# A change to a kernel

A Trainium2 kernel in raw Bass. Each change is traced through the code before it is run; then its result is given, and at the end why.

## The inputs

From the reference program:

~~~python
D_MODEL = 2048
BATCH = 1
SEQ = 256
DEPTH = 2
N_A_LAYERS = DEPTH // 2
N_B_LAYERS = DEPTH - N_A_LAYERS
S5_WIDTH = D_MODEL
S5_GROUP = 16
S5_GROUPS = S5_WIDTH // S5_GROUP
S5_STATE = 64
DT_MIN = 1e-3
DT_MAX = 1e-1
FOX_HEAD_DIM = 128
FOX_HEADS = D_MODEL // FOX_HEAD_DIM
FOX_WIDTH = FOX_HEADS * FOX_HEAD_DIM
Q_BLOCK = 128
RMS_EPS = 1e-6
NEG_INF = -1e30
F32 = jnp.float32
CHUNK = 64
EPS = 1e-6
NEG_INF_2 = -1e30
ROPE_BASE = 10000.0
RET_HEADS = 8
RET_DK = 128
RET_DV = 256
RET_QK_W = RET_HEADS * RET_DK
RET_V_W = RET_HEADS * RET_DV
MLA_HEADS = 16
MLA_Q_RANK = 512
MLA_KV_RANK = 512
MLA_NOPE = 128
MLA_ROPE = 64
MLA_DV = 128
MLA_V_W = MLA_HEADS * MLA_DV
N_BRANCH = 2
IN_SPLITS = (RET_QK_W, RET_QK_W, RET_V_W, RET_V_W, MLA_Q_RANK, MLA_KV_RANK, MLA_ROPE, MLA_V_W, N_BRANCH * D_MODEL)
D_IN = 2 * RET_QK_W + 2 * RET_V_W + MLA_Q_RANK + MLA_KV_RANK + MLA_ROPE + MLA_V_W + N_BRANCH * D_MODEL
_drawn_inputs = setup_inputs
def setup_inputs(seed=0):
    out = dict(first_inputs(seed))
    for name, value in second_inputs(seed + 1).items():
        if name != "x":
            out[name + "_2"] = value
    return out
def setup_inputs(seed=0):
    import zlib
    import numpy as np
    out = dict(_drawn_inputs(seed))
    spreads = {}
    factors = {'s5_a_re': 8.0,
     's5_b_glu': 8.0,
     'kv_norm': 3.648,
     'b_mod_2': 8.0,
     'g_norm_2': 8.0,
     'g_cq_2': 8.0,
     'g_ckv_2': 8.0,
     'w_uq_2': 5.787,
     'g_final_2': 2.82}
    for name, (base, spread) in spreads.items():
        noise = np.random.default_rng([zlib.crc32(name.encode()), seed]).standard_normal(out[name].shape)
        drawn = base * np.exp(spread * noise) if base else spread * noise
        out[name] = __import__('jax').numpy.asarray(drawn.astype(out[name].dtype))
    for name, factor in factors.items():
        out[name] = (out[name] * factor).astype(out[name].dtype)
    return out
~~~

## The kernel

This version passes the check below. Parts that the changes do not touch are left out, as marked.

~~~python
from contextlib import ExitStack
import math
import numpy as np
import concourse.bass as bass
from concourse import mybir
F32 = mybir.dt.float32
F32R = mybir.dt.float32r
I32 = mybir.dt.int32
ALU = mybir.AluOpType
ACT = mybir.ActivationFunctionType
AXX = mybir.AxisListType.X
P = 128
T = 256
D = 2048
KT = D // P
# ... lines 16 to 19 left out
TB = 64
NTB = T // TB
# ... lines 22 to 28 left out
MODW = 1024
MOD_STEPS = KT
# ... lines 31 to 49 left out
JOBS, NBLOCKS = plan()
MOD_JOBS = [(None, n) for n in ("glu", "s5out", "k", "v", "q", "foxz")] + \
# ... lines 52 to 54 left out
VEC_AT = {n: KT * i for i, n in enumerate(VECS)}
# ... lines 56 to 66 left out
GELU_IN, GELU_CUBE = math.sqrt(2 / math.pi), 0.044715
NORMS = [("pre0", 4, D), ("post0", KT, D), ("mid", 4, D), ("post1", KT, D), ("pre_l0", 4, D), ("cq0", 1, 512), ("ckv0", 1, 512),
         ("pre_l1", KT, D), ("cq1", 1, 512), ("ckv1", 1, 512), ("final", KT, D)]
SPLITS = [("pre0", 4), ("gelu", 4), ("s5gated", 4), ("kv", 4), ("pre1", 4), ("foxgated", 4)] + \
         [(f"{n}{l}", g) for l in range(2) for n, g in
          (("pre_l", 4), ("cq", 1), ("ckv", 1), ("mlagated", 4), ("retgated", 4), ("merged", 4))]
def running(pairs):
    out, n = {}, 0
    for name, k in pairs:
        out[name] = n
        n += k
    return out
# ... lines 79 to 85 stand in the diff
ROPE_L = 8 + 1 + 2 * MLA_G
def hybrid_program(nc, x_t, wstream, modstream, vecs, s5_adt, s5_b, s5_c, fox_bf, positions,
                   eye, rope_inv, rope_swap, masks, decay, out, stop=None):
    K = 1024
    BASE, TOP = 16512, 229344
    nblocks = NBLOCKS if stop is None else STOP_BLOCKS[stop]
    with ExitStack() as ctx:
        used = [BASE]
        def at(name, shape, dt, off):
            assert off + 4 * int(np.prod(shape[1:])) <= TOP, (name, off)
            return nc.alloc_sbuf_tensor_at(name, shape, dt, offset=off)
# ... lines 97 to 101 left out
        o_h, o_xs = take(16 * K), take(32 * K)
        o_raw, o_hi, o_lo = take(RAW * 8 * K), take(SPL * 8 * K), take(SPL * 8 * K)
        o_mod, o_macc = take(2 * 4 * K), take(4 * K)
        o_w = [take(16 * K) for _ in range(3)]
        o_cr, o_stg = take(16 * K), take(8 * K)
        h = at("h", [P, KT, T], F32, o_h)
        xs = at("xs", [P, KT, 2, T], F32R, o_xs)
        raw = [at(f"raw{i}", [P, BW], F32, o_raw + i * 8 * K) for i in range(RAW)]
        whi = [at(f"whi{i}", [P, BW], F32R, o_hi + i * 8 * K) for i in range(SPL)]
        wlo = [at(f"wlo{i}", [P, BW], F32R, o_lo + i * 8 * K) for i in range(SPL)]
        modw = [at(f"modw{i}", [P, MODW], F32, o_mod + i * 4 * K) for i in range(2)]
        modacc = at("modacc", [P, MODW], F32, o_macc)
        w1, w2, w3 = (at(f"w{i + 1}", [P, KT, T], F32, o_w[i]) for i in range(3))
# ... lines 115 to 119 left out
        trig = at("trig", [P, 2, 2, T], F32, take(4 * K))
        acctmp = at("acctmp", [P, 2, T], F32, take(2 * K))
        vec = at("vec", [P, NVEC], F32, take(4 * NVEC))
        modv = [at(f"modv{l}", [P, 48], F32, take(192)) for l in range(2)]
        cact = at("cact", [P, KT], F32, take(64))
        gsc = at("gsc", [P, KT], F32, take(64))
        rstd = at("rstd", [P, T], F32, take(K))
        krope = at("krope", [P, T], F32, take(K))
# ... lines 128 to 130 left out
        state = [at(f"state{i}", [P, 2, PAIRS, TB], F32, o) for i, o in enumerate((o_hi, o_xs))]
        s5bd = [at(f"s5bd{i}", [P, PAIRS, 2 * GC], F32, o_xs + i * 8 * K) for i in range(2)]
        s5tmp = [at(f"s5tmp{i}", [P, PAIRS, GC], F32, o_xs + 16 * K + i * 4 * K) for i in range(2)]
        s5braw = at("s5braw", [P, 2, PAIRS, GC], F32, o_w[0])
        s5craw = at("s5craw", [P, 2, PAIRS, GC], F32, o_w[0] + 8 * K)
        bt = [at(f"bt{i}", [P, KT, P], F32, o_w[2] + i * 8 * K) for i in range(2)]
        ct = [at(f"ct{i}", [P, PAIRS, 2 * GC], F32, o_cr + i * 8 * K) for i in range(2)]
        adt = at("adt", [P, 3, PAIRS], F32, o_xs + 24 * K)
        sm = [at(f"sm{i}", [P, PAIRS], F32, o_xs + 25 * K + i * 256) for i in range(12)]
        abar_same = at("abar_same", [P, 2, PAIRS], F32, o_mod)
        abar_cross = at("abar_cross", [P, 2, PAIRS], F32, o_mod + 512)
        hsame = at("hsame", [P, 2, PAIRS], F32, o_mod + K)
# ... lines 143 to 148 stand in the diff
        smx = at("smx", [P, 2, 384], F32, o_stg)
        ptx = at("ptx", [P, 2, 384], F32, o_stg + 3 * K)
        vtx = at("vtx", [P, 2, T], F32, o_stg + 6 * K)
        rvt = at("rvt", [P, 2, 2, T], F32, o_stg + 3 * K)
        cqr = at("cqr", [P, 4, T], F32, o_cr)
        ckr = at("ckr", [P, 4, T], F32, o_cr + 4 * K)
        cqs = at("cqs", [P, 4, 2, T], F32R, o_h)
        cks = at("cks", [P, 4, 2, T], F32R, o_h + 8 * K)
        qkv_b = at("qkv_b", [P, 12, T], F32, o_cr)
        stg_tiles = at("stg_tiles", [P, 8, T], F32, o_stg)
        zsig = at("zsig", [P, 4, T], F32, o_cr + 6 * K)
        angs = [at(f"angs{i}", [P, T], F32, o_stg + i * K) for i in range(4)]
        posi = at("posi", [P, T], I32, o_stg + 7 * K)
# ... lines 162 to 166 left out
        def sem(name):
            if name not in sems:
                sems[name] = ctx.enter_context(nc.semaphore(name))
            return sems[name]
        raw_loaded = [sem(f"raw_loaded{i}") for i in range(RAW)]
        mod_loaded = [sem(f"mod_loaded{i}") for i in range(2)]
        (w_hi_done, w_lo_done, acc_done, acc_low_copied, acc_summed, mod_acc, mod_reduced, mod_added,
         x_staged, x_hi_done, x_lo_done, sq_done, sq_used, ms_ready, ms_rooted, rstd_ready, params_loaded,
         s5_loaded, rope_swapped, rope_done) = map(sem, (
             "w_hi_done", "w_lo_done", "acc_done", "acc_low_copied", "acc_summed", "mod_acc", "mod_reduced",
             "mod_added", "x_staged", "x_hi_done", "x_lo_done", "sq_done", "sq_used", "ms_ready", "ms_rooted",
# ... lines 178 to 182 left out
        def tile(buf, i):
            if isinstance(i, int):
                return buf[:, i, :]
            return buf[:, bass.ds(i, 1), :].rearrange("p a t -> p (a t)")
        def group(buf):
            return lambda g: buf[:, 4 * g:4 * g + 4, :]
        def vcol(name):
            return lambda i: vec[:, VEC_AT[name] + i:VEC_AT[name] + i + 1]
        def stg_half(g):
            return stg[:, g % 2, :, :]
        def head_tile(g, t):
            if g % 2 == 0:
                return w1[:, t, :]
            return qkv_b[:, t, :] if t < 12 else w1[:, t + 2, :]
        def linked(eng, name):
            s, n = sem(name), [0]
            def link(ins):
                n[0] += 1
                ins.then_inc(s, 1)
                eng.wait_ge(s, n[0])
            return link
        def blocks_of(eng, key, block, side=None, fresh=False):
            b0, _, nb, _ = JOBS[key]
# ... lines 206 to 216 left out
            with eng.Fori(1 if first else 0, nb // 4 - final) as i:
# ... lines 218 to 222 left out
        def tiles_of(key, j, s):
            b0, t0, nb, per = JOBS[key]
            if per == 1:
                return [(j + t0, s + t0, j, 0)]
            before = sum(per[:s])
            return [(t0 + before + q, t0 + before + q, before + q, q) for q in range(per[s])]
        def split_ahead(key, j):
            b0, _, nb, _ = JOBS[key]
# ... lines 231 to 236 stand in the diff
        def _(sp):
            sp.dma_start(h[:, :, :], x_t).then_inc(sem("x_loaded"), 16)
            for dst, src in ((vec[:, :], vecs), (ident[:, :], eye), (swaps[:, :, :], rope_swap), (invf[:, :], rope_inv),
                             (bfv[:, :], fox_bf)):
                sp.dma_start(dst, src).then_inc(params_loaded, 16)
            for dst, src in ((adt[:, :, :], s5_adt), (s5braw[:, :, :, :], s5_b), (s5craw[:, :, :, :], s5_c)):
                sp.dma_start(dst, src).then_inc(s5_loaded, 16)
            for n in range(RAW):
                sp.dma_start(raw[n][:, :], wstream[n]).then_inc(raw_loaded[n], 16)
            whole = nblocks // RAW
            with sp.Fori(1, whole) as i:
                for s in range(RAW):
                    sp.wait_ge(w_lo_done, i * RAW + (s - RAW + 1))
                    sp.dma_start(raw[s][:, :], wstream[bass.ds(i * RAW + s, 1), :, :].rearrange("a p n -> (a p) n")
                                 ).then_inc(raw_loaded[s], 16)
            for n in range(whole * RAW, nblocks):
                sp.wait_ge(w_lo_done, n - RAW + 1)
                sp.dma_start(raw[n % RAW][:, :], wstream[n]).then_inc(raw_loaded[n % RAW], 16)
            if stop is None:
                sp.wait_ge(sem("result_ready"), 1)
                sp.dma_start(out, w1[:, :, :]).then_inc(sem("result_stored"), 16)
                sp.wait_ge(sem("result_stored"), 16)
        @block.gpsimd
        def _(pool):
            pool.memset(part[:, :], 1.0 / 256).then_inc(sem("ones_set"), 1)
            pool.memset(ones_1[:, :], 1.0).then_inc(sem("ones_set"), 1)
            if stop == "uz":
                return
            pool.wait_ge(acc_summed, JOBS[(None, "glu")][1])
# ... lines 266 to 275 stand in the diff
            nchunks = len(MOD_JOBS) if stop is None else STOP_CHUNKS[stop]
            for c in range(nchunks):
                if c == 0:
                    load(0, 0)
                    load(1, 1)
                with pool.Fori(1 if c == 0 else 0, MOD_STEPS // 2) as i:
                    for s in range(2):
                        pool.wait_ge(mod_acc, i * 2 + (s + (MOD_STEPS + 1) * c))
                        load(i * 2 + (s + MOD_STEPS * c), s)
        @block.scalar
        def _(act):
# ... lines 287 to 291 left out
            def project(key, side=None):
                b0 = JOBS[key][0]
                def one(j, s):
                    for t, par, _, _ in tiles_of(key, j, s):
# ... lines 296 to 302 left out
            def square_tile(name, buf, ready, n0):
                def side(j):
# ... lines 305 to 307 left out
                    act.activation(stg_tiles[:, j % 8, :], buf[:, j, :], ACT.Square).then_inc(sq_done, 1)
                return side
            def squares(name, src, staging):
                for g in range(NSQUARES[name]):
                    if g >= 2:
                        act.wait_ge(sq_used, SQ_BEFORE[name] + g - 1)
                    act.activation(staging(g), src(g), ACT.Square).then_inc(sq_done, 1)
# ... lines 315 to 317 left out
            def split_x(name, src, dst, tiles):
                if tiles:
                    act.wait_ge(acc_done, tiles)
                for g in range(SPLIT_GROUPS[name]):
                    if name in STAGED_BEFORE:
                        act.wait_ge(x_staged, STAGED_BEFORE[name] + g + 1)
# ... lines 324 to 328 left out
            def attend_slot(a0, k, heads):
                if k + 1 < heads:
                    i, a = k + 1, a0 + k + 1
                    act.wait_ge(sem("att_max"), a + 1)
                    for n, (lo, hi) in enumerate(((0, 128), (128, 384))):
# ... lines 334 to 351 left out
            act.activation(cact[:, :], vec[:, VEC_AT["c"]:VEC_AT["c"] + KT], ACT.Sigmoid).then_inc(sem("c_sigmoid"), 1)
# ... lines 353 to 362 left out
            squares("pre0", group(h), stg_half)
            root("pre0")
            act.wait_ge(sem("b_turned"), 8)
            split_x("pre0", stg_half, xs, 0)
            if stop == "norm0":
                return
            project((None, "u"))
            project((None, "z"))
# ... lines 371 to 376 stand in the diff
                if b:
                    act.wait_ge(sem("s5_scanned"), 4 * TB * (b - 1) + 4)
                for c in range(16):
                    half, r, j = c // 8, c // 4 % 2, c % 4
# ... lines 381 to 386 stand in the diff
                split_hi(32, 32)
# ... lines 388 to 402 stand in the diff
            act.wait_ge(sem("y_done"), 4 * NTB)
            act.dma_start(mask[:, :, :], masks).then_inc(sem("masks_loaded"), 16)
            project((None, "glu"))
            act.wait_ge(acc_summed, JOBS[(None, "s5out")][1])
            for i in range(KT):
                last = act.activation(w3[:, i, :], w3[:, i, :], ACT.Sigmoid, bias=vcol("b_glu")(i))
                if i % 4 == 3:
                    last.then_inc(sem("glu_gate"), 1)
            for g in range(4):
                if g >= 2:
                    act.wait_ge(x_staged, STAGED_BEFORE["s5gated"] + g - 1)
                act.activation(stg_half(g), group(w2)(g), ACT.Sigmoid).then_inc(sem("z_gate"), 1)
            split_x("s5gated", group(w1), xs, JOBS[(None, "s5out")][1])
            project((None, "s5out"), side=square_tile("post0", w3, acc_summed, JOBS[(None, "s5out")][1]))
            root("post0")
            for g in range(4):
# ... lines 419 to 421 left out
                act.activation(stg_half(g), group(h)(g), ACT.Square).then_inc(sq_done, 1)
            root("mid")
            split_x("kv", stg_half, xs, JOBS[(None, "k")][1])
# ... lines 425 to 429 left out
            split_x("pre1", stg_half, xs, JOBS[(None, "q")][1])
            def forget(j):
                if j == 0:
                    act.wait_ge(sem("forget_in"), 1)
                    link(act.activation(fcum[0:FOX_H, 1, :], fcum[0:FOX_H, 0, :], ACT.Abs))
                    act.activation(fcum[0:FOX_H, 1, :], fcum[0:FOX_H, 1, :], ACT.Exp, scale=-1.0).then_inc(sem("forget_exp"), 1)
# ... lines 436 to 440 left out
            for g in range(4):
                act.activation(group(w3)(g), group(w3)(g), ACT.Copy, scale=FOX_SCALE).then_inc(sem("q_scaled"), 1)
            attend_slot(0, -1, FOX_H)
            def z_gate(g):
# ... lines 445 to 447 left out
                act.activation(zsig[:, :, :], group(w1)(g), ACT.Sigmoid).then_inc(sem("silu_gate"), 1)
# ... lines 449 to 456 left out
            for g in range(4):
                act.wait_ge(sem("silu_used"), g + 1)
                act.activation(xs[:, 4 * g:4 * g + 4, 0, :], group(w3)(g), ACT.Copy).then_inc(x_hi_done, 1)
            project((None, "foxout"), side=square_tile("post1", w1, acc_summed, JOBS[(None, "foxout")][1]))
# ... lines 461 to 463 left out
            for l in range(2):
                silu0, gates0 = 4 + 8 * l, 8 * l
                if l == 0:
# ... lines 467 to 473 left out
                    squares("pre_l0", group(h), stg_half)
# ... lines 475 to 477 left out
                split_x(f"pre_l{l}", stg_half, xs, JOBS[(l, "rq")][1])
# ... lines 479 to 490 left out
                def norm_side(j):
                    g = j // 4
                    if j % 4 == 0:
                        act.wait_ge(sem("gn_centred"), 4 * l + g + 1)
                        act.activation(stg_half(0), group(w2)(g), ACT.Square).then_inc(sem("gn_squared"), 1)
# ... lines 496 to 498 left out
                    if j % 4 == 2:
                        act.activation(group(w3)(g), group(w3)(g), ACT.Sigmoid).then_inc(sem("ga_gate"), 1)
                    if j == 15:
                        act.wait_ge(sem("ga_gate"), 4 * l + 4)
                        act.dma_start(away["ga_gate"], w3[:, :, :]).then_inc(sem("ga_away"), 16)
                act.wait_ge(acc_summed, JOBS[(l, "rg")][1])
                project((l, "rg"), side=norm_side)
                def silu_side(j):
# ... lines 507 to 511 left out
                    act.activation(stg_half(j), group(w1)(j), ACT.Sigmoid).then_inc(sem("silu_gate"), 1)
                project((l, "cq"), side=silu_side)
                def cq_side(j):
                    if j == 0:
                        act.wait_ge(sem("silu_used"), silu0 + 4)
                        act.dma_start(away["gated_retention"], w2[:, :, :]).then_inc(sem("gated_away"), 16)
                    if j == 1:
                        squares(f"cq{l}", lambda g: cqr[:, :, :], lambda g: stg_half(0))
# ... lines 520 to 525 left out
                def mg_side(j):
                    if j == 0:
                        squares(f"ckv{l}", lambda g: ckr[:, :, :], lambda g: stg_half(0))
# ... lines 529 to 531 left out
                    if j % 4 == 3:
# ... lines 533 to 536 left out
                        act.activation(stg_half(g), group(w2)(g), ACT.Sigmoid).then_inc(sem("silu_gate"), 1)
# ... lines 538 to 546 left out
                for g in range(4):
                    act.wait_ge(sem("att_stored"), a0 + 4 * g + 4)
                    act.activation(xs[:, 4 * g:4 * g + 4, 0, :], group(w2)(g), ACT.Copy).then_inc(x_hi_done, 1)
                def back_side(j):
                    if j < 4:
                        act.activation(group(w3)(j), group(w3)(j), ACT.Sigmoid).then_inc(sem("gb_gate"), 1)
                    if j == 0:
                        act.wait_ge(sem("gated_away"), 16 * (l + 1))
                        act.wait_ge(x_lo_done, SPLIT_BEFORE[f"mlagated{l}"] + 4)
                        act.dma_start(w2[:, :, :], away["gated_retention"]).then_inc(sem("gated_back"), 16)
# ... lines 557 to 560 left out
                split_x(f"retgated{l}", group(w2), xs, JOBS[(l, "retproj")][1])
                def ga_side(j):
                    if j == 4:
                        act.wait_ge(sem("mla_weighed"), 4 * (l + 1))
                        act.dma_start(w3[:, :, :], away["ga_gate"]).then_inc(sem("ga_back"), 16)
                project((l, "retproj"), side=ga_side)
                split_x(f"merged{l}", group(w1), xs, JOBS[(l, "out")][1])
# ... lines 568 to 574 left out
        def _(dve):
            link = linked(dve, "dve_step")
            def split_lo(n, s):
                dve.wait_ge(w_hi_done, n + 1)
                dve.tensor_tensor(out=wlo[s % SPL][:, :], in0=raw[s % RAW][:, :], in1=whi[s % SPL][:, :].bitcast(F32),
                                  op=ALU.subtract).then_inc(w_lo_done, 1)
            def project(key, dest, rows=P, side=None):
                b0 = JOBS[key][0]
                mod = MOD_JOBS.index(key) if key in MOD_JOBS else None
                if mod is not None:
                    if mod:
# ... lines 586 to 603 stand in the diff
                    l, c = divmod(mod, MOD_CHUNKS)
                    b = VEC_AT[f"b_mod{l}"] + 8 * c
                    dve.tensor_tensor(out=modv[l][:, 8 * c:8 * c + 8], in0=bank[5][:, 0:8], in1=vec[:, b:b + 8],
                                      op=ALU.add).then_inc(mod_added, 1)
                    dve.wait_ge(mod_added, mod + 1)
            def rms(name):
                dve.wait_ge(sq_used, SQ_BEFORE[name] + NSQUARES[name])
                dve.tensor_scalar(rstd[:, :], bank[0][:, 0:T], 256 / OVER[name], EPS, ALU.mult, ALU.add
# ... lines 612 to 620 left out
            def norm_split(name, src, scale, shift=None, staged=stg_half, dst=xs):
                n, g0 = SPLIT_GROUPS[name], SPLIT_BEFORE[name]
                for g in range(n + 1):
                    if g < n:
                        if g >= 2:
                            dve.wait_ge(x_lo_done, g0 + g - 1)
                        for k in range(4):
                            ins = dve.scalar_tensor_tensor(out=staged(g)[:, k, :], in0=src[:, 4 * g + k, :], scalar=scale(4 * g + k),
                                                           in1=rstd[:, :], op0=ALU.mult, op1=ALU.mult)
                            if shift is not None:
                                ins.then_inc(sem("norm_scaled"), 1)
                                normed[0] += 1
                        if shift is not None:
                            for k in range(4):
                                dve.wait_ge(sem("norm_scaled"), normed[0] - 3 + k)
                                ins = dve.tensor_scalar(staged(g)[:, k, :], staged(g)[:, k, :], shift(4 * g + k), None, ALU.add)
                        ins.then_inc(x_staged, 1)
                    if g >= 1:
                        split_x(name, staged, dst, g - 1)
            def add_normed(src, scale, total):
                for i in range(KT):
                    dve.scalar_tensor_tensor(out=src[:, i, :], in0=src[:, i, :], scalar=scale(i), in1=rstd[:, :],
                                             op0=ALU.mult, op1=ALU.mult).then_inc(sem("post_scaled"), 1)
                for g in range(4):
                    dve.wait_ge(sem("post_scaled"), KT * total + 4 * g + 4)
                    dve.tensor_tensor(out=group(h)(g), in0=group(h)(g), in1=group(src)(g), op=ALU.add
                                      ).then_inc(sem("residual"), 1)
                dve.wait_ge(sem("residual"), 4 * total + 4)
            def reduce_angle(dst, src, k, quarter):
                link(dve.tensor_scalar(k, src, 1 / (2 * math.pi), 0.25 if quarter else 0.0, ALU.mult, ALU.add))
                link(dve.tensor_scalar(k, k, MAGIC, None, ALU.add))
                link(dve.tensor_scalar(k, k, MAGIC, None, ALU.subtract))
                link(dve.scalar_tensor_tensor(out=dst, in0=k, scalar=-TWO_PI_1, in1=src, op0=ALU.mult, op1=ALU.add))
                link(dve.scalar_tensor_tensor(out=dst, in0=k, scalar=-TWO_PI_2, in1=dst, op0=ALU.mult, op1=ALU.add))
                link(dve.scalar_tensor_tensor(out=dst, in0=k, scalar=-TWO_PI_3, in1=dst, op0=ALU.mult, op1=ALU.add))
                if quarter:
                    link(dve.tensor_scalar(dst, dst, math.pi / 2, None, ALU.add))
                return dve.tensor_scalar(dst, dst, PI, -PI, ALU.min, ALU.max)
            def tt(out_, a, b, op):
                return dve.tensor_tensor(out=out_, in0=a, in1=b, op=op)
            def rope(u, swapped, x, tmp, kind, n):
# ... lines 662 to 665 left out
                tt(x, x, tmp, ALU.add).then_inc(rope_done, 1)
            def attend_slot(a0, k, heads, scale, kind, finish):
                if k + 1 < heads:
# ... lines 669 to 672 left out
                    link(dve.scalar_tensor_tensor(out=smx[:, i % 2, :], in0=bank[i % 2][:, 0:384], scalar=scale,
                                                  in1=mask[:, kind, :], op0=ALU.mult, op1=ALU.add))
# ... lines 675 to 709 left out
            link(tt(S[7], S[7], S[8], ALU.add))
# ... lines 711 to 713 left out
            link(tt(S[8], S[8], S[9], ALU.add))
# ... lines 715 to 721 left out
            for r, (x, y, op) in enumerate(((0, 1, ALU.subtract), (1, 0, ALU.add))):
# ... lines 723 to 733 left out
            tt(cact[:, :], cact[:, :], vec[:, VEC_AT["c"]:VEC_AT["c"] + KT], ALU.mult).then_inc(sem("cact_ready"), 1)
            if stop == "prep":
                return
            split_lo(0, 0)
            split_lo(1, 1)
            rms("pre0")
            norm_split("pre0", h, vcol("norm_pre0"))
            if stop == "norm0":
                return
            project((None, "u"), lambda j: tile(w1, j))
            project((None, "z"), lambda j: tile(w2, j))
# ... lines 745 to 754 stand in the diff
                    if n0:
                        dve.wait_ge(scanned, n0)
                    tt(hsame[:, :, :], abar_same[:, :, :], prev, ALU.mult).then_inc(scanned, 1)
                    tt(hcross[:, :, :], abar_cross[:, :, :], prev[:, ::-1, :], ALU.mult).then_inc(scanned, 1)
                    dve.wait_ge(scanned, n0 + 1)
                    tt(hsame[:, :, :], hsame[:, :, :], now, ALU.add).then_inc(scanned, 1)
                    dve.wait_ge(scanned, n0 + 3)
                    tt(now, hsame[:, :, :], hcross[:, :, :], ALU.add).then_inc(scanned, 1)
            def y_out(b):
                if b:
                    dve.wait_ge(sem("s5_out"), 2 * b)
                ub = w1[:, :, b * TB:(b + 1) * TB]
                tt(ytmp[:, :, :], ub, over(vec[:, VEC_AT["s5_d"]:VEC_AT["s5_d"] + KT], TB), ALU.mult).then_inc(sem("y_skip"), 1)
                dve.wait_ge(sem("y_skip"), b + 1)
                dve.wait_ge(sem("y_done"), 4 * (b + 1))
                for half in range(2):
                    ks = slice(8 * half, 8 * half + 8)
# ... lines 772 to 797 stand in the diff
            dve.wait_ge(sem("cact_ready"), 1)
            project((None, "glu"), lambda j: tile(w3, j))
            for g in range(4):
                dve.wait_ge(sem("glu_gate"), g + 1)
                link(tt(group(w1)(g), group(w1)(g), group(w3)(g), ALU.mult))
                link(tt(group(w1)(g), group(w1)(g), group(w2)(g), ALU.mult))
                dve.wait_ge(sem("z_gate"), g + 1)
                tt(group(w1)(g), group(w1)(g), stg_half(g), ALU.mult).then_inc(x_staged, 1)
            for g in range(4):
                dve.wait_ge(x_staged, STAGED_BEFORE["s5gated"] + g + 1)
                split_x("s5gated", group(w1), xs, g)
            project((None, "s5out"), lambda j: tile(w3, j))
            rms("post0")
            add_normed(w3, vcol("norm_post0"), 0)
# ... lines 812 to 817 left out
            project((None, "k"), lambda j: tile(w1, j))
            project((None, "v"), lambda j: tile(w2, j))
            project((None, "f"), lambda j: krope[0:FOX_H, :], rows=FOX_H)
            F = [fcum[0:FOX_H, i, :] for i in range(5)]
            def forget(j):
                if j == 0:
                    dve.tensor_scalar(F[0], krope[0:FOX_H, :], bfv[:, :], None, ALU.add).then_inc(sem("forget_in"), 1)
                    dve.wait_ge(sem("forget_exp"), 1)
                    dve.tensor_scalar(F[1], F[1], 1.0, None, ALU.add).then_inc(sem("forget_1p"), 1)
                if j == 1:
# ... lines 828 to 830 left out
                    link(dve.tensor_tensor_scan(out=F[2], data0=F[3], data1=F[0], initial=0.0, op0=ALU.mult, op1=ALU.add))
                    dve.tensor_scalar(F[4], F[2], -1.0, None, ALU.mult).then_inc(sem("cum_ready"), 1)
            norm_split("pre1", h, vcol("norm_pre1"))
            project((None, "q"), lambda j: tile(w3, j), side=forget)
# ... lines 835 to 839 left out
            def fox_slot(k):
                attend_slot(0, k, FOX_H, 1.0, 0, lambda i, o: dve.tensor_copy(w3[:, i, :], o))
            def z_mul(g):
                dve.wait_ge(sem("att_stored"), 4 * g + 4)
                silu_mul(0, g, group(w1)(g), zsig[:, :, :], group(w3)(g))
# ... lines 845 to 849 left out
            project((None, "foxz"), lambda j: tile(w1, j), side=fox_side)
# ... lines 851 to 853 left out
            for g in range(4):
                dve.wait_ge(sem("silu_used"), g + 1)
                split_x("foxgated", group(w3), xs, g)
            project((None, "foxout"), lambda j: tile(w1, j))
            rms("post1")
            add_normed(w1, vcol("norm_post1"), 1)
            if stop == "fox":
                return
            for l in range(2):
# ... lines 863 to 871 left out
                link(dve.tensor_scalar(gsc[:, :], mv[:, KT:2 * KT], 1.0, None, ALU.add))
# ... lines 873 to 875 left out
                project((l, "rq"), lambda j: tile(w1, j))
                project((l, "rk"), lambda j: tile(w1, j + RET_H))
                def rope_side(j):
                    if j == 1:
                        dve.wait_ge(sem("trig_ready"), 2)
                    if j % 2:
                        u = j // 2
                        rope(ROPE_L * l + u, bank[u % 4][:, :], w1[:, 2 * u:2 * u + 2, :], stg[:, u % 2, 0:2, :], 0, 2)
                project((l, "rv"), lambda j: tile(w2, j), side=rope_side)
                def ret_side(j):
# ... lines 886 to 898 left out
                    if i >= 0:
                        dve.wait_ge(sem("ret_out"), RET_H * l + i + 1)
                        dve.tensor_copy(w2[:, 2 * i:2 * i + 2, :], bank[4 + i % 2][:, :].rearrange("p (a t) -> p a t", a=2)
                                        ).then_inc(sem("ret_stored"), 1)
                project((l, "ga"), lambda j: tile(w3, j), side=ret_side)
                pair = lambda ap: ap.rearrange("p (a b) t -> p a b t", a=2)
                vst = stg[:, 1, 0:2, :]
                def norm_side(j):
                    g = j // 4
                    n = 4 * l + g + 1
                    if j % 4 == 0:
                        dve.wait_ge(sem("gn_mean"), n)
                        mean = bank[0][:, :].rearrange("p (a b t) -> p a b t", a=2, b=1).to_broadcast([P, 2, 2, T])
                        tt(pair(group(w2)(g)), pair(group(w2)(g)), mean, ALU.subtract).then_inc(sem("gn_centred"), 1)
                    if j % 4 == 1:
                        dve.wait_ge(sem("gn_var"), n)
                        dve.tensor_scalar(vst, bank[1][:, :].rearrange("p (a t) -> p a t", a=2), EPS, None, ALU.add
                                          ).then_inc(sem("gn_eps"), 1)
                    if j % 4 == 2:
# ... lines 918 to 920 left out
                        tt(pair(group(w2)(g)), pair(group(w2)(g)), vb, ALU.mult).then_inc(sem("gn_normed"), 1)
                project((l, "rg"), lambda j: tile(w1, j), side=norm_side)
                dve.wait_ge(sem("gn_normed"), 4 * l + 4)
                project((l, "cq"), lambda j: tile(cqr, j),
                        side=lambda j: silu_mul(silu0, j, group(w1)(j), stg_half(j), group(w2)(j)))
# ... lines 926 to 930 left out
                def mg_side(j):
# ... lines 932 to 936 left out
                    if j % 4 == 3:
                        g = j // 4
                        dve.wait_ge(sem("silu_gate"), silu0 + 4 + g + 1)
                        tt(group(w2)(g), group(w2)(g), stg_half(g), ALU.mult).then_inc(sem("silu_used"), 1)
                dve.wait_ge(sem("gated_away"), 16 * (l + 1))
                project((l, "mg"), lambda j: tile(w2, j), side=mg_side)
                dve.wait_ge(sem("silu_used"), silu0 + 8)
                a0 = FOX_H + MLA_H * l
                def mla_slot(k):
                    attend_slot(a0, k, MLA_H, MLA_SCALE, 1, lambda i, o: tt(w2[:, i, :], w2[:, i, :], o, ALU.mult))
                for g in range(MLA_G):
# ... lines 948 to 956 left out
                    project((l, f"gb{g}"), lambda j: w3[:, HG * g + j, :], side=lambda j: mla_slot(HG * g + j - 1))
# ... lines 958 to 960 left out
                for g in range(4):
                    split_x(f"mlagated{l}", group(w2), xs, g)
                project((l, "mlaproj"), lambda j: tile(w1, j))
                dve.wait_ge(sem("gated_back"), 16 * (l + 1))
                for g in range(4):
                    split_x(f"retgated{l}", group(w2), xs, g)
                dve.wait_ge(acc_summed, JOBS[(l, "retproj")][1])
                def merge_side(j):
                    if j < 4:
                        dve.wait_ge(sem("gb_gate"), 4 * l + j + 1)
                        tt(group(w1)(j), group(w1)(j), group(w3)(j), ALU.mult).then_inc(sem("mla_weighed"), 1)
# ... lines 972 to 974 left out
                    if j >= 8:
# ... lines 976 to 978 left out
                        link(tt(two(w3), two(w3), two(w2), ALU.mult))
                        ins = tt(two(w1), two(w1), two(w3), ALU.add)
                        if j % 2:
                            ins.then_inc(x_staged, 1)
                        else:
                            ins.then_inc(sem("merged_half"), 1)
                project((l, "retproj"), lambda j: tile(w2, j), side=merge_side)
                for g in range(4):
                    dve.wait_ge(sem("merged_half"), 4 * l + g + 1)
                    dve.wait_ge(x_staged, STAGED_BEFORE[f"merged{l}"] + g + 1)
                    split_x(f"merged{l}", group(w1), xs, g)
                dve.wait_ge(sem("residual_back"), 16 * (l + 1))
                def residual_side(j):
                    dve.wait_ge(acc_summed, JOBS[(l, "out")][1] + j + 1)
                    dve.scalar_tensor_tensor(out=h[:, j, :], in0=w2[:, j, :], scalar=mv[:, 2 * KT + j:2 * KT + j + 1],
                                             in1=h[:, j, :], op0=ALU.mult, op1=ALU.add).then_inc(sem("h_updated"), 1)
                project((l, "out"), lambda j: tile(w2, j), side=residual_side)
# ... lines 996 to 1000 left out
            for i in range(KT):
                last = dve.scalar_tensor_tensor(out=w1[:, i, :], in0=h[:, i, :], scalar=vcol("g_final")(i), in1=rstd[:, :],
# ... lines 1003 to 1005 left out
        def _(pe):
            def project(key, x_split, fresh=None, cols=P, kts=KT, side=None, before_mod=None):
                b0 = JOBS[key][0]
                def one(j, s):
                    pe.wait_ge(w_lo_done, j + (b0 + 1))
                    w = (b0 + s) % SPL
                    for t, par, _, q in tiles_of(key, j, s):
                        if positive(j, t - 1):
                            pe.wait_ge(acc_summed, t - 1)
                        for k in range(kts):
                            if fresh and isinstance(j, int) and j == 0 and q == 0 and k % 4 == 0:
# ... lines 1017 to 1024 left out
                if key in MOD_JOBS:
                    mod = MOD_JOBS.index(key)
                    pe.wait_ge(mod_acc, (MOD_STEPS + 1) * (mod + 1))
                    if before_mod:
                        pe.wait_ge(*before_mod)
                    for j in range(MODW // P):
                        mm = pe.matmul(bank[5][:, j:j + 1], modacc[:, j * P:(j + 1) * P], ones_1[:, :], start=True, stop=True)
# ... lines 1032 to 1087 left out
            rms("pre0", stg_half)
# ... lines 1089 to 1092 left out
            if stop == "uz":
                return
            def inputs(b):
                pe.wait_ge(sem("u_sliced"), b + 1)
                for c in range(16):
# ... lines 1098 to 1101 left out
                    for k in range(8):
                        for q in range(4):
                            mm = pe.matmul(bank[j][32 * q:32 * q + 32, k * TB:(k + 1) * TB], bt[r][rows, 8 * half + k, 32 * q:32 * q + 32],
                                           uslice[b % 2][rows, 8 * half + k, :], start=True, stop=True)
                            if k == 7:
                                mm.then_inc(sem("bu_done"), 1)
            def outputs(b):
                pe.wait_ge(sem("s5_scanned"), 4 * TB * (b + 1))
                if b >= 2:
                    pe.wait_ge(sem("s5_out"), 2 * (b - 1))
                for k in range(KT):
                    for r in range(2):
                        for j in range(4):
                            mm = pe.matmul(ybank[b % 2][k // 8][32 * j:32 * j + 32, k % 8 * TB:(k % 8 + 1) * TB],
# ... lines 1116 to 1120 left out
            for b in range(NTB + 1):
                if b < NTB:
# ... lines 1123 to 1125 left out
            if stop == "scan":
                return
            if stop == "gelu":
                return
            project((None, "glu"), xs, fresh="gelu")
# ... lines 1131 to 1133 left out
            rms("mid", stg_half)
# ... lines 1135 to 1142 left out
            def fox_scores(i, b):
                sel = ident[:, i:i + 1]
                for n, (lo, m) in enumerate(((0, P), (P, T))):
                    o = b[:, lo:lo + m]
                    pe.matmul(o, w3[:, i, n * P:(n + 1) * P], w1[:, i, 0:m], start=True, stop=False)
# ... lines 1148 to 1151 left out
            fox_slot = lambda k: attend_slot(0, k, FOX_H, fox_scores, lambda i: w2[:, i, :])
# ... lines 1153 to 1157 left out
            project((None, "foxout"), xs, fresh="foxgated", side=sum_side("post1"))
# ... lines 1159 to 1161 left out
            for l in range(2):
                if l == 0:
                    pe.wait_ge(ms_ready, NORM_NO["pre_l0"])
                    rms("pre_l0", stg_half)
                project((l, "rq"), xs, fresh=f"pre_l{l}")
                project((l, "rk"), xs)
                def rope_side(j):
                    if j % 2:
# ... lines 1170 to 1174 left out
                        rope(bank[u % 4][:, :], w1[:, 2 * u:2 * u + 2, :], 0)
                project((l, "rv"), xs, side=rope_side)
                def ret_score(i):
# ... lines 1178 to 1180 left out
                    q, k, b = w1[:, i, :], w1[:, RET_H + i, :], bank[i % 2]
# ... lines 1182 to 1185 left out
                    for m in range(2):
                        for e in range(2):
                            mm = pe.transpose(bank[2 + i % 2][:, m * T + e * P:m * T + (e + 1) * P],
                                              w2[:, 2 * i + e, m * P:(m + 1) * P], ident[:, :])
# ... lines 1190 to 1215 left out
                def norm_side(j):
                    g = j // 4
                    if j % 4 == 0:
                        pe.wait_ge(sem("ret_stored"), RET_H * (l + 1))
                        src, b, done = group(w2)(g), bank[0], sem("gn_mean")
                    elif j % 4 == 1:
                        pe.wait_ge(sem("gn_squared"), 4 * l + g + 1)
                        src, b, done = stg_half(0), bank[1], sem("gn_var")
# ... lines 1224 to 1232 left out
                project((l, "ckv"), xs, side=lambda j: rms(f"cq{l}", lambda g: stg_half(0)) if j == 2 else None)
                project((l, "kr"), xs)
                def mg_side(j):
                    if j == 1:
                        rms(f"ckv{l}", lambda g: stg_half(0))
# ... lines 1238 to 1242 left out
                def mla_scores(i, b):
# ... lines 1244 to 1248 left out
                    for n, (lo, w) in enumerate(((0, P), (P, T))):
# ... lines 1250 to 1265 left out
                    project((l, f"gb{g}"), xs, side=lambda j: mla_slot(HG * g + j - 1))
                for k in range(MLA_H - 1, MLA_H + 2):
                    mla_slot(k)
                project((l, "mlaproj"), xs, fresh=f"mlagated{l}", before_mod=(sem("att_stored"), a0 + MLA_H))
                project((l, "retproj"), xs, fresh=f"retgated{l}")
                nxt = "pre_l1" if l == 0 else "final"
                project((l, "out"), xs, fresh=f"merged{l}", side=sum_side(nxt))
                sum_tile(nxt, KT - 1)
# ... lines 1274 to 1279 stand in the diff
               "layer1": _end((1, "out"))}
STOP_CHUNKS = {"s5": 2, "fox": 6, "layer0": 12, "layer1": 12}
_INS = ["x_t", "wstream", "modstream", "vecs", "s5_adt", "s5_b", "s5_c", "fox_bf", "positions",
        "eye", "rope_inv", "rope_swap", "masks", "decay"]
def shape_constants():
    out = {"eye": np.eye(P, dtype=np.float32)}
    inv = np.zeros((P, 2), np.float32)
    p = np.arange(P)
    for j, dim in enumerate((128, 64)):
# ... lines 1289 to 1293 left out
    for j, dim in enumerate((128, 64)):
# ... lines 1295 to 1302 left out
    for j, seen in enumerate((k <= q, k // 64 <= q // 64)):
# ... lines 1304 to 1380 left out
~~~

## The check

Each version is built for the chip and then run in the instruction-level simulator with its race detector on. The run must end, and the outputs must be finite and agree with the reference within bounds. A version can fail by a data race, a semaphore race, a deadlock, NaN or inf, wrong values, a read of memory that it has not written, or a refusal by the build. The simulator fills memory that was never written with NaN and refuses most reads of bytes that still belong to an earlier tile.

## Change 1, to the kernel above

~~~diff
--- before.py
+++ after.py
@@ -79,7 +79,7 @@
 NORM_NO = {n: i for i, (n, _, _) in enumerate(NORMS)}
 SQ_BEFORE = running([(n, k) for n, k, _ in NORMS])
 SPLIT_BEFORE = running(SPLITS)
-STAGED_BEFORE = running([(n, g) for n, g in SPLITS if n[:-1] not in ("mlagated", "retgated") and n != "foxgated"])
+STAGED_BEFORE = running([(n, g) for n, g in SPLITS if n[:-1] not in ("mlagated", "retgated") and n not in ("gelu", "foxgated")])
 NSQUARES = {n: k for n, k, _ in NORMS}
 OVER = {n: f for n, _, f in NORMS}
 SPLIT_GROUPS = dict(SPLITS)
@@ -143,6 +143,7 @@
         hcross = at("hcross", [P, 2, PAIRS], F32, o_mod + K + 512)
         uslice = [at(f"uslice{i}", [P, KT, TB], F32, o_stg + i * 4 * K) for i in range(2)]
         ytmp = at("ytmp", [P, KT, TB], F32, o_mod + 2 * K)
+        gtmp = at("gtmp", [P, KT, TB], F32, o_mod + 6 * K)
         mask = at("mask", [P, 2, 384], F32, o_cr + 12 * K)
         dmat = at("dmat", [P, RET_H, 384], F32, o_cr)
         fcum = at("fcum", [P, 5, T], F32, o_cr)
@@ -231,6 +232,17 @@
             return not isinstance(j, int) or (b0 + j + SPL < nblocks and not (key == (None, "z") and j >= nb - SPL))
         def positive(j, n):
             return not isinstance(n, int) or n > 0
+        def y_of(b):
+            return w1[:, :, b * TB:(b + 1) * TB]
+        def gelu(eng, b):
+            eng.wait_ge(sem("gelu_squared"), b + 1)
+            eng.tensor_scalar(gtmp[:, :, :], gtmp[:, :, :], GELU_CUBE, 1.0, ALU.mult, ALU.add).then_inc(sem("gelu_cubic"), 1)
+            eng.wait_ge(sem("gelu_cubic"), b + 1)
+            eng.tensor_tensor(out=gtmp[:, :, :], in0=gtmp[:, :, :], in1=y_of(b), op=ALU.mult).then_inc(sem("gelu_arg"), 1)
+            eng.wait_ge(sem("gelu_tanh"), b + 1)
+            eng.tensor_scalar(gtmp[:, :, :], gtmp[:, :, :], 0.5, 0.5, ALU.mult, ALU.add).then_inc(sem("gelu_share"), 1)
+            eng.wait_ge(sem("gelu_share"), b + 1)
+            eng.tensor_tensor(out=y_of(b), in0=gtmp[:, :, :], in1=y_of(b), op=ALU.mult).then_inc(sem("gelu_done"), 1)
         engines = ctx.enter_context(ExitStack())
         block = engines.enter_context(nc.Block())
         @block.sync
@@ -266,10 +278,12 @@
             for b in range(NTB):
                 if b >= 2:
                     pool.wait_ge(sem("bu_done"), 64 * (b - 1))
-                pool.tensor_copy(uslice[b % 2][:, :, :], w1[:, :, b * TB:(b + 1) * TB]).then_inc(sem("u_sliced"), 1)
+                pool.tensor_copy(uslice[b % 2][:, :, :], y_of(b)).then_inc(sem("u_sliced"), 1)
+            for b in range(NTB - 1):
+                gelu(pool, b)
             if stop in ("scan", "gelu"):
                 return
-            pool.wait_ge(sem("s5_out"), 2 * NTB)
+            pool.wait_ge(sem("gelu_done"), NTB)
             def load(m, s):
                 src = modstream[m] if isinstance(m, int) else modstream[bass.ds(m, 1), :, :].rearrange("a p n -> (a p) n")
                 pool.dma_start(modw[s][:, :], src).then_inc(mod_loaded[s], 16)
@@ -371,6 +385,13 @@
             if stop == "uz":
                 return
             act.wait_ge(acc_done, 32)
+            def gelu_act(b):
+                act.wait_ge(sem("s5_out"), 2 * (b + 1))
+                if b:
+                    act.wait_ge(sem("gelu_done"), b)
+                act.activation(gtmp[:, :, :], y_of(b), ACT.Square).then_inc(sem("gelu_squared"), 1)
+                act.wait_ge(sem("gelu_arg"), b + 1)
+                act.activation(gtmp[:, :, :], gtmp[:, :, :], ACT.Tanh, scale=GELU_IN).then_inc(sem("gelu_tanh"), 1)
             for b in range(NTB):
                 if b >= 2:
                     act.wait_ge(sem("y_done"), 4 * (b - 1))
@@ -381,6 +402,9 @@
                     act.wait_ge(sem("bu_done"), 4 * (b * 16 + c + 1))
                     act.activation(state[b % 2][:, r, :, :].rearrange("q (k j) t -> q j k t", j=4)[:, j, 8 * half:8 * half + 8, :],
                                    bank[j][:, :].rearrange("q (k t) -> q k t", t=TB), ACT.Copy).then_inc(sem("bu_copied"), 1)
+                if b >= 2:
+                    gelu_act(b - 2)
+            gelu_act(NTB - 2)
             act.wait_ge(sem("y_done"), 4 * (NTB - 1))
             act.wait_ge(sem("s5_scanned"), 4 * TB * (NTB - 1) + 4)
             if nblocks > 32:
@@ -388,15 +412,8 @@
                 split_hi(33, 33)
             if stop == "scan":
                 return
-            act.wait_ge(sem("s5_out"), 2 * NTB)
-            for g in range(5):
-                if g < 4:
-                    if g >= 2:
-                        act.wait_ge(x_staged, STAGED_BEFORE["gelu"] + g - 1)
-                    act.activation(stg_half(g), group(w1)(g), ACT.Square).then_inc(sem("gelu_squared"), 1)
-                if g >= 1:
-                    act.wait_ge(sem("gelu_arg"), g)
-                    act.activation(stg_half(g - 1), stg_half(g - 1), ACT.Tanh, scale=GELU_IN).then_inc(sem("gelu_tanh"), 1)
+            gelu_act(NTB - 1)
+            act.wait_ge(sem("gelu_done"), NTB)
             split_x("gelu", group(w1), xs, 32)
             if stop == "gelu":
                 return
@@ -586,18 +603,18 @@
                         dve.wait_ge(mod_reduced, mod)
                     dve.memset(modacc[:, :], 0.0).then_inc(mod_acc, 1)
                 def one(j, s):
+                    if mod is not None:
+                        dve.wait_ge(mod_loaded[s % 2], j * 8 + (8 * (mod * MOD_STEPS - s % 2) + 16))
+                        dve.wait_ge(mod_acc, j + (1 + (MOD_STEPS + 1) * mod))
+                        dve.scalar_tensor_tensor(out=modacc[:, :], in0=modw[s % 2][:, :],
+                                                 scalar=cact[:, bass.ds(j, 1)] if not isinstance(j, int) else cact[:, j:j + 1],
+                                                 in1=modacc[:, :], op0=ALU.mult, op1=ALU.add).then_inc(mod_acc, 1)
                     for t, par, jt, _ in tiles_of(key, j, s):
                         dve.wait_ge(acc_low_copied, t + 1)
                         dve.tensor_tensor(out=dest(jt), in0=acc[par % 2][0:rows, 0:T], in1=acctmp[0:rows, par % 2, :],
                                           op=ALU.add).then_inc(acc_summed, 1)
                     if split_ahead(key, j):
                         split_lo(j + (b0 + SPL), b0 + s + SPL)
-                    if mod is not None:
-                        dve.wait_ge(mod_loaded[s % 2], j * 8 + (8 * (mod * MOD_STEPS - s % 2) + 16))
-                        dve.wait_ge(mod_acc, j + (1 + (MOD_STEPS + 1) * mod))
-                        dve.scalar_tensor_tensor(out=modacc[:, :], in0=modw[s % 2][:, :],
-                                                 scalar=cact[:, bass.ds(j, 1)] if not isinstance(j, int) else cact[:, j:j + 1],
-                                                 in1=modacc[:, :], op0=ALU.mult, op1=ALU.add).then_inc(mod_acc, 1)
                 blocks_of(dve, key, one, side)
                 if mod is not None:
                     dve.wait_ge(mod_reduced, mod + 1)
@@ -745,10 +762,10 @@
             if stop == "uz":
                 return
             link(dve.memset(state[1][:, :, :, TB - 1], 0.0))
-            def scan(b):
+            def scan(b, t0=0, t1=TB):
                 dve.wait_ge(sem("bu_copied"), 16 * (b + 1))
                 scanned = sem("s5_scanned")
-                for t in range(TB):
+                for t in range(t0, t1):
                     n0 = 4 * (b * TB + t)
                     now = state[b % 2][:, :, :, t]
                     prev = state[b % 2][:, :, :, t - 1] if t else state[1 - b % 2][:, :, :, TB - 1]
@@ -772,26 +789,19 @@
                     tt(ub[:, ks, :], ytmp[:, ks, :], ybank[b % 2][half][:, :].rearrange("q (k t) -> q k t", t=TB), ALU.add
                        ).then_inc(sem("s5_out"), 1)
             for b in range(NTB):
-                scan(b)
+                scan(b, 0, TB // 2)
                 if b:
                     y_out(b - 1)
+                scan(b, TB // 2)
             if nblocks > 32:
                 split_lo(32, 32)
                 split_lo(33, 33)
             y_out(NTB - 1)
             if stop == "scan":
                 return
-            dve.wait_ge(sem("s5_out"), 2 * NTB)
+            dve.wait_ge(sem("gelu_done"), NTB - 1)
+            gelu(dve, NTB - 1)
             for g in range(4):
-                dve.wait_ge(sem("gelu_squared"), g + 1)
-                link(dve.tensor_scalar(stg_half(g), stg_half(g), GELU_CUBE, 1.0, ALU.mult, ALU.add))
-                tt(stg_half(g), stg_half(g), group(w1)(g), ALU.mult).then_inc(sem("gelu_arg"), 1)
-                dve.wait_ge(sem("gelu_tanh"), g + 1)
-                link(dve.scalar_tensor_tensor(out=group(w1)(g), in0=stg_half(g), scalar=1.0, in1=group(w1)(g),
-                                              op0=ALU.add, op1=ALU.mult))
-                dve.tensor_scalar(group(w1)(g), group(w1)(g), 0.5, None, ALU.mult).then_inc(x_staged, 1)
-            for g in range(4):
-                dve.wait_ge(x_staged, STAGED_BEFORE["gelu"] + g + 1)
                 split_x("gelu", group(w1), xs, g)
             if stop == "gelu":
                 return
@@ -1274,6 +1284,13 @@
                 if stop == f"layer{l}":
                     break
         engines.close()
+        if stop is not None:
+            with nc.Block() as b2:
+                @b2.sync
+                def _(sp):
+                    for i, t in enumerate((h, w1, w2, h if stop in ("uz", "scan", "gelu") else w3)):
+                        sp.dma_start(out[i], t[:, :, :]).then_inc(sem("dbg"), 16)
+                    sp.wait_ge(sem("dbg"), 64)
 def _end(key):
     return JOBS[key][0] + JOBS[key][2]
 STOP_BLOCKS = {"prep": 4, "norm0": 4, "uz": 32, "scan": 32, "gelu": 32, "s5": 64, "fox": 145, "layer0": _end((0, "out")),
~~~

### Trace

1. Hunks in order.
 - `STAGED_BEFORE` drops "gelu": semaphore `x_staged` is renumbered.
 - `gtmp`, [P, 16, 64] F32, is placed at `o_mod + 6 * K`.
 - Helpers `y_of` and `gelu(eng, b)` use `gtmp`, `w1`, `gelu_cubic`, `gelu_arg`, `gelu_share`, `gelu_done`.
 - Pool runs `gelu` for b = 0..2; its weight loads now wait for `gelu_done` 4.
 - ScalarE gets `gelu_act(b)`, at b = 2 and 3 in the loop and twice after it; the old group loop over `stg` goes.
 - VectorE's modulation step moves ahead of the accumulator sum in `project`.
 - `scan` is cut in halves, with `y_out(b - 1)` between them.
 - VectorE runs `gelu` for b = 3; its old loop and the `x_staged` waits go.
 - A debug store block is added for `stop is not None`.

2. Does `gtmp` overlap something live? It takes 16·64·4 = 4096 bytes, offsets 6K to 10K from `o_mod`. `ytmp` ends at 2K + 4K = 6K; `hsame` and `hcross` end at 2K. `o_mod` has 8K, then `o_macc` 4K. With consecutive takes, `gtmp` lies on the upper half of `modw1` and the lower half of `modacc`. No total grows. Their first writers must come after the last `gtmp` read.

3. `modw1`: Pool's `load(1, 1)` now follows `pool.wait_ge(sem("gelu_done"), NTB)`. Counts: Pool adds 3, VectorE 1. The fourth is attached to VectorE's final multiply, the last `gtmp` reader. `load(0, 0)` overwrites `abar`, `hsame` and part of `ytmp`; their last uses precede `s5_out` 8, and `gelu_done` 4 follows `gelu_squared` 4, which follows `act.wait_ge(sem("s5_out"), 2 * (b + 1))` at b = 3. Covered.

4. `modacc`: VectorE's `memset(modacc)` for glu has mod = 0, so no `mod_reduced` wait. The final multiply reads `gtmp` earlier on the same queue. ScalarE issues `split_x("gelu", ...)` after `gelu_done` 4, and VectorE's low split needs the high part. The body of VectorE's `split_x` is left out, but visible `norm_split` calls it without waiting for its own `x_staged`, so the order has to come through `x_hi_done`. The same chain orders the low split's read of slice 3 of `w1` after VectorE's own write. Slices 0..2 are ordered by `dve.wait_ge(sem("gelu_done"), NTB - 1)`.

5. Handshake for b = 0. ScalarE waits for `s5_out` 2, squares into `gtmp`, `gelu_squared` 1. Pool makes the cubic factor, `gelu_cubic` 1, waits for it, multiplies by y, `gelu_arg` 1. ScalarE applies tanh, `gelu_tanh` 1. Pool forms 0.5t + 0.5, `gelu_share` 1, waits, writes y, `gelu_done` 1. Each Pool step after another has a completion wait, which the Trainium skill's GPSIMD Engine Reference asks for only across cores. For b = 1, `act.wait_ge(sem("gelu_done"), b)` guards reuse of the single `gtmp`. Pool reads y after `s5_out` through ScalarE.

6. Can a wait be met by the wrong engine? `gelu_cubic`, `gelu_arg`, `gelu_share` and `gelu_done` have two incrementing engines. VectorE first waits for `gelu_done` 3, when Pool's third round is over and every earlier count is 3. Its increments give 4, which its waits demand. No ambiguity remains. Pool never increments afterwards.

7. Deadlock, first trips. VectorE: `scan(0)` halves, `scan(1, 0, 32)` on `bu_copied` 32, `y_out(0)` on `y_done` 4. TensorE's outputs(0) needs `s5_scanned` 256, given by scan(0). ScalarE at b = 2 waits for `y_done` 4 and `s5_scanned` 260, met by the first step of scan(1). It copies 16 tiles, then `gelu_act(0)` waits for `s5_out` 2, which needs nothing from block 2. Pool reaches `gelu(0)` after copying slice 3, which waits for `bu_done` 128, from inputs(1), already copied.

8. Middle and last. b = 3 on ScalarE: `y_done` 8 needs `s5_scanned` 512, from scan(1)'s second half, and `s5_scanned` 516 the first step of scan(2), fed by `bu_copied` 48, issued before `gelu_act(0)`. After the copies `gelu_act(1)` needs `s5_out` 4, from `y_out(1)` behind scan(2)'s first half. `gelu_act(2)` needs `s5_out` 6: VectorE reaches `y_out(2)` after scan(3)'s first half with `bu_copied` 64 done, and `y_done` 12 from outputs(2), which needs 768 and `s5_out` 2. Then `split_hi(32)` releases VectorE's `split_lo(32)`, `y_out(3)` gives `s5_out` 8, and `gelu_act(3)` pairs with VectorE. No cycle.

9. Does splitting `scan` lose a dependency? At t = 32, `n0` = 4(64b + 32), and `dve.wait_ge(scanned, n0)` covers step 31. `y_out` touches `ytmp`, `w1` and `ybank[(b-1) % 2]`, none used by scan. TensorE's outputs(b) uses the other `ybank` pair; outputs(2) waits for `s5_out` 2. No bank collision arises.

10. Race on `w1`: Pool writes slice b while VectorE writes slice b+1 and reads others. The slices are disjoint columns inside each row of 256. The passing code already lets Pool's copy of slice 3 and `y_out(0)` overlap, so interleaved slices are distinguished. Pool's slice 0..3 reads all precede its gelu writes.

11. `xs` and `stg`: the high split of gelu overwrites `state[1]`; `gelu_done` 4 implies `s5_out` 8 and so `y_done` 16, TensorE's last read. `stg` was gelu staging; now the first later writer is the `z_gate` Sigmoid, over `uslice`. ScalarE had waited for `bu_done` 256, which closes TensorE's reads.

12. `x_staged` count: pre0 gives 4, the gelu 4 are gone, "s5gated" base becomes 4. Its first stage gives 5, and z_gate g = 2 waits for 4 + 2 − 1 = 5. ScalarE's `split_x` waits only `if name in STAGED_BEFORE`, so gelu skips it and relies on the `gelu_done` 4 wait. Consistent.

13. The modulation move: could VectorE block on `mod_loaded`? Step j = 0 needs 16 from `load(0, 0)`. Pool's load 2 waits for `mod_acc` 2 (memset plus step 0). At chunk 1, load 16 waits for 17, load 17 for 18, the next memset. None depends on a later accumulator sum, so no cycle. The last `mod_acc` now comes before the last accumulator sum, so TensorE may write `bank[5]` earlier. The `acc` banks are defined in left-out lines; nothing printed puts them on bank 5.

14. Values and operands: 0.5y(1 + tanh(c(y + 0.044715y³))) is matched. Pool operands are all SBUF F32. The debug block is skipped for a full run.

15. Weighing: no fault is found. The riskiest new access is `gtmp` over `modw1` and `modacc`, closed by `pool.wait_ge(sem("gelu_done"), NTB)` and the gelu split chain. Residual doubt lies in unseen uses of that region and of `STAGED_BEFORE["gelu"]`. The forecast is that the version will pass.

Verdict before the run: it passes the check (chance of passing: 86 in 100).

### Result

The version passed the check.

## Why change 1 passed

A near version failed with a data race:

~~~text
RaceCondition: Single-core race (core 0)
WRITE(modw1_60) without proper synchronization with prior op WRITE(gtmp_114) which is Activation instruction #159, but this WRITE is only synchronized with Activation instructions through #158. The current op is SDMA packets on SWDGE queue 0 (qPoolDynamic) engines 0,1,2,3,4,5,6,7,8,9,10,11,12,13,14,15 (#1 on engine 0).
Prior Instruction I-937 : ACT Activation wait:S[gelu_done]>=3 out=[dt.float32@gtmp_114_set:[[1024, 128], [1, 1024]]] in=[dt.float32@w1_62_set+192:[[4096, 128], [256, 16], [1, 64]], 0, 1, 0] func=ActivationFunctionType.Square  update:S[gelu_squared]++1
[cut]
~~~

From that version to this one:

~~~diff
--- before.py
+++ after.py
@@ -284,5 +284,5 @@
             if stop in ("scan", "gelu"):
                 return
-            pool.wait_ge(sem("s5_out"), 2 * NTB)
+            pool.wait_ge(sem("gelu_done"), NTB)
             def load(m, s):
                 src = modstream[m] if isinstance(m, int) else modstream[bass.ds(m, 1), :, :].rearrange("a p n -> (a p) n")
~~~

The fragile place is the overlay of `gtmp` at `o_mod + 6 * K`. Its 4096 bytes run from 6K to 10K, over the upper half of `modw[1]` (4K to 8K) and the first 2K of `modacc`. Pool's `load(1, 1)` makes the first fill of `modw[1]` by DMA, so it must come after every `gtmp` access of the last round, b = 3.

That round runs on ScalarE and VectorE. Pool's own `gelu` calls end at b = 2, so Pool's queue says nothing about it. `pool.wait_ge(sem("gelu_done"), NTB)` closes the gap. Pool gives three increments, and the fourth rides on VectorE's final multiply, behind `gelu_share`, `gelu_tanh`, `gelu_arg` and `gelu_squared` of round 3.

The near version waited for `s5_out` 8. That count only permits ScalarE's last Square to start. The message names that Square: it reads `w1_62_set+192` (column 3·64), waits for `gelu_done` 3 and writes 1024 elements per partition of `gtmp_114`. The other side is the SWDGE write to `modw1_60`, ordered only through ScalarE instruction #158 while the Square is #159.

The deciding rule, that a DMA's write must be synchronized with another engine's earlier write to shared bytes, comes from the message. The overlap comes from the code's offsets. Chip behaviour was not run.

The trace in hindsight. The forecast was right. Step 3 decided it: it tied the first fill of `modw1` to `gelu_done` 4 (3 from Pool, 1 from VectorE) and named the fourth increment as the last `gtmp` read. Step 2 had already found the overlap that the near version's message shows. 

Step 4 inferred the `x_hi_done` wait inside VectorE's `split_x`, whose body is left out. Step 13 relied on the unseen definition of the `acc` banks for the earlier `bank[5]` write. The pass settles, for the simulator only, these doubts and step 15's about unseen uses of the region and of `STAGED_BEFORE["gelu"]`.

To carry over. When a scratch buffer is laid over a DMA prefetch buffer and its last round moves to other engines, check that the prefetching queue waits for a count that only the final round's last access can complete, not for the count that lets that round begin.
